# A change to a kernel

A Trainium2 kernel in raw Bass. Each change is traced through the code before it is run; then its result is given, and at the end why.

## The inputs

From the reference program:

~~~python
D_MODEL = 1024
BATCH = 1
SEQ = 256
DEPTH = 2
HEAD_DIM_A = 64
HEADS_PER_GROUP_A = 4
DIL_GROUPS = ((128, 1), (512, 4), (2048, 16))
N_HEADS_A = HEADS_PER_GROUP_A * len(DIL_GROUPS)
DA = N_HEADS_A * HEAD_DIM_A
DA_OUT = HEADS_PER_GROUP_A * HEAD_DIM_A
POOL_WINDOWS = (2, 4, 8, 16)
POOL_GROUP_DIM = 128
DB = POOL_GROUP_DIM * len(POOL_WINDOWS)
N_HEADS_C = 8
QK_NOPE = 64
QK_ROPE = 32
V_DIM = 64
Q_LORA = 384
KV_LORA = 256
DC = N_HEADS_C * V_DIM
ROPE_THETA = 10000.0
N_EXPERTS = 64
TOP_K = 8
N_GROUPS = 8
TOPK_GROUPS = 4
EXPERT_FF = 256
SHARED_FF = 256
ROUTED_SCALE = 2.5
MOE_BLOCK = 128
Q_BLOCK = 128
EPS = 1e-6
NEG = -1e30
N_IN = 3 * DA + DB + Q_LORA + KV_LORA + QK_ROPE + 3 * D_MODEL
kernel_name = 'hybrid_dilated_pool_mla_moe_adaln'
~~~

The reference program's inputs, by name, type and shape:

~~~text
x: float32 [1, 256, 1024]
c: float32 [1, 1024]
positions: int32 [1, 256]
ada_mix_w: float32 [2, 1024, 3072]
ada_mix_b: float32 [2, 3072]
norm_mix_g: float32 [2, 1024]
w_in: float32 [2, 1024, 6560]
pool_w: float32 [2, 4, 128, 128]
pool_scale: float32 [2, 512]
cq_norm_g: float32 [2, 384]
ckv_norm_g: float32 [2, 256]
w_uq: float32 [2, 384, 768]
w_ukv: float32 [2, 256, 1024]
w_oa: float32 [2, 256, 1024]
w_ob: float32 [2, 512, 1024]
w_oc: float32 [2, 512, 1024]
w_out: float32 [2, 1024, 1024]
ada_ffn_w: float32 [2, 1024, 3072]
ada_ffn_b: float32 [2, 3072]
norm_ffn_g: float32 [2, 1024]
router_w: float32 [2, 1024, 64]
router_bias: float32 [2, 64]
exp_w1: float32 [2, 64, 1024, 256]
exp_w3: float32 [2, 64, 1024, 256]
exp_w2: float32 [2, 64, 256, 1024]
sh_w1: float32 [2, 1024, 256]
sh_w3: float32 [2, 1024, 256]
sh_w2: float32 [2, 256, 1024]
final_g: float32 [1024]
~~~

## The kernel

This version passes the check below. Parts that the changes do not touch are left out, as marked.

~~~python
from contextlib import ExitStack
import math
import numpy as np
import concourse.bass as bass
import concourse.mybir as mybir
F32 = mybir.dt.float32
F32R = mybir.dt.float32r
BF16 = mybir.dt.bfloat16
I32 = mybir.dt.int32
ALU = mybir.AluOpType
ACT = mybir.ActivationFunctionType
AX_X = mybir.AxisListType.X
P = 128
D = 1024
KD = D // P
T = 256
TB = T // P
DEPTH = 2
DH = 64
HEADS_A = 12
DILATIONS = (1, 4, 16)
N_BACK = 128
DA = HEADS_A * DH
DB = 512
WINDOWS = (2, 4, 8, 16)
HEADS_C = 8
NOPE, ROPE = 64, 32
QK = NOPE + ROPE
Q_LORA, KV_LORA = 384, 256
JQ, JKV = Q_LORA // P, KV_LORA // P
DC = HEADS_C * DH
HEADS = HEADS_A + HEADS_C
NE = 64
FF = 256
GROUP = 8
TOPK_GROUPS = 4
ROUTED_SCALE = 2.5
EPS = 1e-6
NEG = -1e30
TAKEN = -3e38
SLOTS = 64
BATCH_ITEMS = 4
MAX_EXTRA = 40
ITEMS = NE + MAX_EXTRA
NOT_HERE = 512.0
NO_ITEM = 1024.0
W_SLOTS = 2
ADA_SLOTS = 2
ADA0_SLOTS = 8
RAW = 6
HI = ("hi_a", "hi_b", "hi_c")
LO = ("lo_a", "lo_b", "lo_c")
COL_QK, COL_V = 0, 2 * DA
COL_U = 3 * DA
COL_C = COL_U + DB
COL_KR = COL_C + Q_LORA + KV_LORA
COL_G = COL_KR + ROPE
W_LOADS = [("w_in", COL_U, 512), ("w_in", COL_C, 512), ("w_in", COL_C + 512, 160)]
# ... lines 59 to 62 left out
W_BRANCH_ROWS = (("w_oa", 0, 2), ("w_ob", 2, 4), ("w_oc", 6, 4))
W_AT = {}
for _n, _load in enumerate(W_LOADS):
    W_AT.setdefault(_load[:2], _n)
W_LANDED = []
for _n, _load in enumerate(W_LOADS):
    W_LANDED.append((W_LANDED[_n - W_SLOTS] if _n >= W_SLOTS else 0) + (48 if _load[0] == "w_o" else 16))
UNITS = [(pair, qb) for pair in range(HEADS // 2) for qb in range(TB)]
GATE_GROUPS = [(c, blk) for c in range(6) for blk in range(TB)]
class Count:
    def __init__(self, eng, sem):
        self.eng, self.sem, self.n = eng, sem, 0
    def inc(self, ins):
        self.n += 1
        ins.then_inc(self.sem, 1)
    def wait(self):
        self.eng.wait_ge(self.sem, self.n)
    def step(self, ins):
        self.inc(ins)
        self.wait()
def hybrid_trunk(nc, t, out):
    stack = ExitStack()
    with stack:
        def sb(name, shape, dt=F32, where=stack):
            return where.enter_context(nc.sbuf_tensor(name, shape, dt))
        def sem(name):
            return stack.enter_context(nc.semaphore(name))
        bank = [stack.enter_context(nc.psum_tensor(f"bank{i}", [P, 512], F32)) for i in range(8)]
        x = sb("x", [P, TB, D])
        ident = sb("ident", [P, P])
# ... lines 93 to 102 left out
        item_scratch = nc.dram_tensor("item_scratch", [ITEMS, T], BF16, kind="Internal").ap()
# ... lines 104 to 110 left out
        def ada_source(w, n):
            return w.rearrange("(p k) n -> p k n", k=KD)[:, n // 2, 1536 * (n % 2):1536 * (n % 2 + 1)]
        def ada_step(dve, ring, n, loaded, used):
            k, half = (n // 2) % KD, n % 2
            slots = len(loaded)
            dve.wait_ge(loaded[n % slots], 16 * (n // slots + 1))
            acc = ada_acc[:, 1536 * half:1536 * (half + 1)]
            if k == 0:
                ins = dve.tensor_scalar(acc, ring[:, n % slots], silu_c[:, 0:1], None, ALU.mult)
            else:
                dve.wait_ge(used, n - 1)
                ins = dve.scalar_tensor_tensor(acc, ring[:, n % slots], silu_c[:, k:k + 1], acc,
                                               ALU.mult, ALU.add)
            ins.then_inc(used, 1)
        with ExitStack() as scope, nc.Block() as block:
# ... lines 126 to 137 left out
            def _(sp):
                sp.dma_start(c_col[:], t["c"][0].rearrange("(p k) -> p k", k=KD)).then_inc(setup_dma, 16)
                sp.dma_start(pos_i[:], t["positions"][0].rearrange("(b p) -> p b", p=P),
                             allow_slow_non_contiguous=True).then_inc(setup_dma, 16)
                for n in range(2 * KD):
                    if n >= ADA0_SLOTS:
                        sp.wait_ge(ada0_used, n - ADA0_SLOTS + 1)
                    sp.dma_start(ada0_ring[:, n % ADA0_SLOTS], ada_source(t["ada_mix_w"][0], n)
                                 ).then_inc(ada0_loaded[n % ADA0_SLOTS], 16)
                sp.dma_start(x[:], t["x"][0].rearrange("(b p) d -> p b d", p=P)).then_inc(setup_dma, 16)
                sp.wait_ge(setup_dma, 48)
            @block.gpsimd
            def _(pool):
                pool.memset(ident[:], 0.0).then_inc(pool_setup, 1)
                pool.memset(ones[:], 1.0).then_inc(pool_setup, 1)
                pool.iota(diff[:], [[P, TB], [-1, T]], base=0, channel_multiplier=1).then_inc(pool_setup, 1)
# ... lines 154 to 170 left out
            def _(act):
                act.wait_ge(setup_dma, 32)
                act.activation(silu_c[:], c_col[:], ACT.Silu).then_inc(act_setup, 1)
                act.wait_ge(dve_setup, 2)
                act.activation(cos_sin[:], ang[:], ACT.Sin).then_inc(act_setup, 1)
# ... lines 176 to 200 left out
            def _(dve):
# ... lines 202 to 205 left out
                own.wait()
                dve.nop().then_inc(dve_setup, 1)
                dve.wait_ge(act_setup, 1)
                for n in range(2 * KD):
# ... lines 210 to 229 left out
        S = {}
        for n in names:
            S[n] = sem(n)
        w_loaded = [sem(f"w_loaded{i}") for i in range(W_SLOTS)]
# ... lines 234 to 236 left out
        def norm_act(act, own, squares):
            for blk in range(TB):
                own.inc(act.activation(squares, x[:, blk], ACT.Square, accum_out=small[:, blk:blk + 1]))
                own.wait()
            act.nop().then_inc(S["norm_act"], 1)
            act.wait_ge(S["norm_dve"], 1)
            act.activation(small[:, 4:6], small[:, 2:4], ACT.Sqrt).then_inc(S["norm_act"], 1)
        def norm_dve(dve, own):
            dve.wait_ge(S["norm_act"], 1)
            own.step(dve.tensor_scalar(small[:, 6:8], small[:, 0:2], 1.0 / D, EPS, ALU.mult, ALU.add))
            dve.reciprocal(small[:, 2:4], small[:, 6:8]).then_inc(S["norm_dve"], 1)
            dve.wait_ge(S["norm_act"], 2)
            own.step(dve.tensor_tensor(small[:, 8:10], small[:, 4:6], small[:, 4:6], ALU.mult))
            own.step(dve.tensor_tensor(small[:, 8:10], small[:, 8:10], small[:, 6:8], ALU.mult))
            own.step(dve.tensor_scalar(small[:, 8:10], small[:, 8:10], -0.5, 1.5, ALU.mult, ALU.add))
            own.step(dve.tensor_tensor(small[:, 4:6], small[:, 4:6], small[:, 8:10], ALU.mult))
        def turn_pe(pe, xn, banks):
            for k in range(KD):
                for blk in range(TB):
                    mm = pe.transpose(banks[k // 2][:, (k % 2) * T + blk * P:(k % 2) * T + blk * P + P],
                                      xn[:, blk, k::KD], ident[:])
                if k % 2:
                    mm.then_inc(S["turned_ready"], 1)
        def modulate_act(act, hT, banks, which):
            for k in range(KD):
                if k % 2 == 0:
                    act.wait_ge(S["turned_ready"], k // 2 + 1)
                mm = act.activation(hT[:, k], banks[k // 2][:, (k % 2) * T:(k % 2 + 1) * T], ACT.Identity,
                                    bias=mod_b[:, which, k:k + 1], scale=mod_a[:, which, k:k + 1])
            mm.then_inc(S["hT_ready"], 1)
# ... lines 267 to 279 left out
            def _(sp):
                sp.dma_start(final_g[:], t["final_g"].rearrange("(a d) -> a d", a=1).to_broadcast([P, D])
                             ).then_inc(S["final_in"], 16)
                for blk in range(TB):
                    sp.wait_ge(S["norm_ready"], blk + 1)
                    sp.dma_start(out[0, blk * P:(blk + 1) * P, :], y[:, blk]).then_inc(S["out_done"], 16)
                sp.wait_ge(S["out_done"], 16 * TB)
            @block.scalar
            def _(act):
                norm_act(act, Count(act, S["act_own"]), squares[:])
            @block.vector
            def _(dve):
                norm_dve(dve, Count(dve, S["dve_own"]))
                dve.wait_ge(S["final_in"], 16)
                for blk in range(TB):
                    dve.scalar_tensor_tensor(y[:, blk], x[:, blk], small[:, 4 + blk:5 + blk], final_g[:],
                                             ALU.mult, ALU.mult).then_inc(S["norm_ready"], 1)
def mixer_block(nc, t, layer, g, sb, block):
    S, bank, x, ident, ones = g["S"], g["bank"], g["x"], g["ident"], g["ones"]
    mask, rcount, cos_sin, silu_c = g["mask"], g["rcount"], g["cos_sin"], g["silu_c"]
    mod_a, mod_b, gate_ffn, small = g["mod_a"], g["mod_b"], g["gate_ffn"], g["small"]
    w_loaded, ada_loaded, ada_acc = g["w_loaded"], g["ada_loaded"], g["ada_acc"]
# ... lines 302 to 318 left out
    mix = qT_mix[:, :].rearrange("p (b d) -> p b d", b=TB)
# ... lines 320 to 322 left out
    mixT = kT_mixT[:, :].rearrange("p (k t) -> p k t", k=KD)
# ... lines 324 to 335 left out
    scaled = sb("scaled", [P, 3, 512])
# ... lines 337 to 347 left out
    N_SMALL = 10
    gate_bank = (6, 4)
    def w_view(n, rows, width):
        return wring[:, n % W_SLOTS, 0:rows * width].rearrange("p (r n) -> p r n", r=rows)
    first = [("T", W_AT["w_in", COL_U], 0, 2, uT[:, 0:2]), ("T", W_AT["w_in", COL_U], 256, 2, uT[:, 2:4]),
             ("C", W_AT["w_in", COL_C], 0, 2, 0), ("C", W_AT["w_in", COL_C], 256, 2, 2),
             ("C", W_AT["w_in", COL_C + 512], 0, 1, 4),
             ("N2", W_AT["w_in", COL_C + 512], 128, ROPE, q_y[:, :, HEADS_C * QK + NOPE:])]
    second = []
    for i in range(3):
        for half in range(2):
            second.append(("T", W_AT["w_in", COL_QK + 512 * i], 256 * half, 2,
                           qkT[:, 4 * i + 2 * half:4 * i + 2 * half + 2]))
    second += [("N", W_AT["w_in", COL_V], 0, (blk, 512), va[:, blk, 0:512]) for blk in range(TB)]
    second += [("N2", W_AT["w_in", COL_V + 512], 0, 256, va[:, :, 512:768])]
    second += [("Q", W_AT["w_uq", 0], 0, (blk, 512), q_y[:, blk, 0:512]) for blk in range(TB)]
    second += [("Q2", W_AT["w_uq", 0], 512, 256, q_y[:, :, 512:768])]
    second += [("K", W_AT["w_ukv", 0], 2 * h, 2, kcT[0:NOPE, 2 * h:2 * h + 2]) for h in range(4)]
    second += [("V", W_AT["w_ukv", 0], 0, blk, vc[:, blk]) for blk in range(TB)]
    gate_projections = [("G", W_AT["w_in", COL_G + 512 * c], 0, (blk, 512), tanh_g[:, blk, 512 * c:512 * c + 512])
             for c, blk in GATE_GROUPS]
    projections = first + second + gate_projections
    last_of_load = {p[1]: n for n, p in enumerate(projections)}
    def gates_at(u):
        n = len(GATE_GROUPS) - 1
        return range(u * n // 20, (u + 1) * n // 20) if u < 20 else range(0)
    def scales(pair):
        return DH ** -0.5 if pair < 6 else QK ** -0.5
    @block.sync
    def _(sp):
        loads = [(pool_w[:], t["pool_w"][layer].rearrange("g c d -> c g d")),
                 (pscale, t["pool_scale"][layer].rearrange("(g p) -> p g", p=P)),
                 (lat_g[:, 0:JQ], t["cq_norm_g"][layer].rearrange("(j p) -> p j", p=P)),
                 (lat_g[:, JQ:5], t["ckv_norm_g"][layer].rearrange("(j p) -> p j", p=P))]
        for i, kind in enumerate(("mix", "ffn")):
            bias = t[f"ada_{kind}_b"][layer]
            loads += [(g_col[i], t[f"norm_{kind}_g"][layer].rearrange("(p k) -> p k", k=KD)),
                      (shift_col[i], bias[0:D].rearrange("(p k) -> p k", k=KD)),
                      (scale_col[i], bias[D:2 * D].rearrange("(p k) -> p k", k=KD))]
        assert len(loads) == N_SMALL
        for dst, src in loads:
            sp.dma_start(dst, src, allow_slow_non_contiguous=True).then_inc(S["consts_in"], 16)
        for n, (src, col, width) in enumerate(W_LOADS):
            if n == 0:
                continue
            if n == 2:
                for i, kind in enumerate(("mix", "ffn")):
                    sp.dma_start(gates[i][:], t[f"ada_{kind}_b"][layer][2 * D:3 * D].rearrange("(a d) -> a d", a=1)
                                 .to_broadcast([P, D])).then_inc(S["gate_bias_in"], 16)
            if n >= W_SLOTS:
                held = n - W_SLOTS
                if held in last_of_load:
                    sp.wait_ge(S["proj_ready"], last_of_load[held] + 1)
                else:
                    sp.wait_ge(S["branch_ready"], TB * (held - W_AT["w_o", 0] + 1))
            if src == "w_o":
                for name, row, rows in W_BRANCH_ROWS:
                    sp.dma_start(w_view(n, 10, 512)[:, row:row + rows],
                                 t[name][layer][:, col:col + 512].rearrange("(j p) n -> p j n", p=P)
                                 ).then_inc(w_loaded[n % W_SLOTS], 16)
                continue
            w = t[src][layer]
            if src in ("w_in", "w_out"):
                dst = w_view(n, KD, width)
                sp.dma_start(dst, w[:, col:col + width].rearrange("(p k) n -> p k n", k=KD)
                             ).then_inc(w_loaded[n % W_SLOTS], 16)
            else:
                rows, width = w.shape[0] // P, w.shape[1]
                sp.dma_start(w_view(n, rows, width), w.rearrange("(j p) n -> p j n", p=P)
                             ).then_inc(w_loaded[n % W_SLOTS], 16)
    @block.scalar
    def _(act):
        own = Count(act, S["act_own"])
        def load_ada(n):
            src = t["ada_ffn_w"][layer] if n < 2 * KD else t["ada_mix_w"][next_layer]
            if n >= ADA_SLOTS:
                act.wait_ge(S["ada_used"], n - ADA_SLOTS + 1)
            act.dma_start(ada_ring[:, n % ADA_SLOTS], g["ada_source"](src, n % (2 * KD))
                          ).then_inc(ada_loaded[n % ADA_SLOTS], 16)
        next_layer = act.snap((layer + 1) % DEPTH)
        act.dma_start(w_view(0, KD, W_LOADS[0][2]), t["w_in"][layer][:, W_LOADS[0][1]:W_LOADS[0][1] + W_LOADS[0][2]]
                      .rearrange("(p k) n -> p k n", k=KD)).then_inc(w_loaded[0], 16)
        g["norm_act"](act, own, squares)
        act.wait_ge(S["mod_ready"], 1)
        g["modulate_act"](act, hT, bank[2:6], 0)
        for n in range(ADA_SLOTS):
            load_ada(n)
        def take_projection(n):
            kind, load, col, size, dst = projections[n]
            act.wait_ge(S["proj_ready"], n + 1)
            ps = bank[n % 2]
            if kind in ("T", "K"):
                rows = P if kind == "T" else NOPE
                ins = act.activation(dst, ps[0:rows, 0:size * T].rearrange("p (j t) -> p j t", j=size), ACT.Copy)
            elif kind == "C":
                src = ps[:, 0:size * T].rearrange("p (j t) -> p j t", j=size)
                act.activation(raw_c[:, dst:dst + size], src, ACT.Copy)
                ins = act.activation(sq_c[:, dst:dst + size], src, ACT.Square)
            elif kind in ("N2", "Q2"):
                ins = act.activation(dst, ps[:, 0:TB * size].rearrange("p (b n) -> p b n", b=TB), ACT.Copy)
            elif kind == "G":
                ins = act.activation(dst, ps[:], ACT.Tanh, scale=0.5)
            else:
                ins = act.activation(dst, ps[:], ACT.Copy)
            ins.then_inc(S["proj_taken"], 1)
            if n + ADA_SLOTS < 2 * KD:
                load_ada(n + ADA_SLOTS)
        for n in range(len(first)):
            take_projection(n)
        act.wait_ge(S["rstd_sq"], 1)
        act.activation(rstd[:, :, 0], rstd[:, :, 1], ACT.Sqrt).then_inc(S["rstd_sq"], 1)
        for n in range(len(first), len(first) + len(second)):
            if n == len(first) + 12:
                act.wait_ge(S["sums_ready"], 1)
            take_projection(n)
# ... lines 463 to 468 left out
        for i in range(5):
            act.wait_ge(S["qt_ready"], i + 1)
            src = bank[2 + i % 2][0:QK, :].rearrange("p (j t) -> p j t", j=2)
            if i < 4:
                ins = act.activation(qcT[:, 2 * i:2 * i + 2], src, ACT.Copy)
# ... lines 474 to 479 left out
        for u in range(len(UNITS) + 2):
# ... lines 481 to 494 left out
            if u >= 2:
                pair, qb = UNITS[u - 2]
                act.wait_ge(S["o_ready"], u - 1)
                act.activation(heads_o[:, qb, 2 * pair:2 * pair + 2],
                               bank[7][:, 0:2 * DH].rearrange("p (h e) -> p h e", h=2),
                               ACT.Copy).then_inc(S["o_taken"], 1)
        for qb in range(TB):
            act.wait_ge(S["coef_in"], qb + 1)
# ... lines 503 to 508 left out
        for i in range(4):
            act.wait_ge(S["mixt_ready"], i + 1)
            act.activation(mixT[:, 2 * i:2 * i + 2], bank[6 + i % 2][:].rearrange("p (j t) -> p j t", j=2),
                           ACT.Copy, scale=0.5).then_inc(S["mixt_taken"], 1)
    @block.vector
    def _(dve):
        own = Count(dve, S["dve_own"])
        def ada_steps(a, b):
            for n in range(a, b):
                g["ada_step"](dve, ada_ring, n, ada_loaded, S["ada_used"])
# ... lines 519 to 532 left out
        for blk in range(TB):
# ... lines 534 to 552 left out
        own.wait()
        dve.nop().then_inc(S["pooled_ready"], 1)
        ada_steps(2, 6)
        dve.wait_ge(S["sums_ready"], 1)
# ... lines 557 to 571 left out
        own.inc(dve.memset(q_y[:, :, HEADS_C * QK:HEADS_C * QK + NOPE], 0.0))
        dve.wait_ge(S["proj_taken"], len(first) + 12)
        for blk in range(TB):
            heads = q_y[:, blk].rearrange("p (h e) -> p h e", e=QK)
# ... lines 576 to 582 left out
            own.step(dve.tensor_tensor(x2, rope_t[:, 2], rope_t[:, 3], ALU.add))
        dve.nop().then_inc(S["rope_ready"], 1)
        take_sums(1)
        for u in range(len(UNITS) + 1):
# ... lines 587 to 609 left out
            if u >= 1:
                pair, qb = UNITS[u - 1]
                nk = P * (qb + 1)
                dve.wait_ge(S["pt_ready"], u)
# ... lines 614 to 618 left out
            if u < 2 * KD:
                ada_steps(2 * KD + u, 2 * KD + u + 1)
        dve.wait_ge(S["o_taken"], len(UNITS))
        for qb in range(TB):
            nm = neg_max[:, qb, 0:HEADS_A].rearrange("p (g h) -> p g h", g=3)
# ... lines 624 to 629 left out
            own.wait()
            dve.nop().then_inc(S["coef_in"], 1)
        for qb in range(TB):
            f = fac[:, 2 * qb].rearrange("p (g h) -> p g h", g=3)
            w = fac[:, 2 * qb + 1].rearrange("p (g h) -> p g h", g=3)
            dve.wait_ge(S["coef_out"], qb + 1)
            own.step(dve.tensor_tensor(w, f, den[:, qb, 0:HEADS_A].rearrange("p (g h) -> p g h", g=3), ALU.mult))
            own.step(dve.tensor_tensor(w[:, 0], w[:, 0], w[:, 1], ALU.add))
            own.step(dve.tensor_tensor(w[:, 0], w[:, 0], w[:, 2], ALU.add))
            own.inc(dve.reciprocal(w[:, 1], w[:, 0]))
            own.step(dve.reciprocal(den[:, qb, HEADS_A:], den[:, qb, HEADS_A:]))
            for grp in range(3):
                own.inc(dve.tensor_tensor(f[:, grp], f[:, grp], w[:, 1], ALU.mult))
            own.wait()
            own.inc(dve.tensor_tensor(heads_o[:, qb, 0:HEADS_A], heads_o[:, qb, 0:HEADS_A],
                                      fac[:, 2 * qb, :, None].to_broadcast([P, HEADS_A, DH]), ALU.mult))
            yc = y_nat[:, qb, 4 * DH:].rearrange("p (h e) -> p h e", e=DH)
            own.inc(dve.tensor_tensor(yc, heads_o[:, qb, HEADS_A:], den[:, qb, HEADS_A:, None].to_broadcast(
                [P, HEADS_C, DH]), ALU.mult))
            own.wait()
            ya = y_nat[:, qb, 0:4 * DH].rearrange("p (h e) -> p h e", e=DH)
            own.step(dve.tensor_tensor(ya, heads_o[:, qb, 0:4], heads_o[:, qb, 4:8], ALU.add))
            dve.tensor_tensor(ya, ya, heads_o[:, qb, 8:12], ALU.add).then_inc(S["y_ready"], 1)
        for n in range(2 * TB):
            half, blk = n // TB, n % TB
            dve.wait_ge(S["branch_ready"], n + 1)
            for br in range(3):
                own.inc(dve.scalar_tensor_tensor(
                    scaled[:, br], tanh_g[:, blk, D * br + 512 * half:D * br + 512 * (half + 1)], 1.0,
                    bank[3 * (n % 2) + br][:], ALU.add, ALU.mult))
            own.wait()
            dve.nop().then_inc(S["branch_taken"], 1)
            own.step(dve.tensor_tensor(scaled[:, 0], scaled[:, 0], scaled[:, 1], ALU.add))
            dst = mix[:, blk, 512 * half:512 * (half + 1)]
            own.step(dve.tensor_tensor(dst, scaled[:, 0], scaled[:, 2], ALU.add))
        dve.nop().then_inc(S["mix_ready"], 1)
        for n in range(2 * TB):
            half, blk = n // TB, n % TB
            dve.wait_ge(S["res_ready"], n + 1)
            cut = slice(512 * half, 512 * (half + 1))
            own.step(dve.tensor_tensor(scaled[:, 0], gate_mix[:, cut], bank[n][:], ALU.mult))
            own.step(dve.tensor_tensor(x[:, blk, cut], x[:, blk, cut], scaled[:, 0], ALU.add))
    @block.tensor
    def _(pe):
        def sum_columns():
            for part in range(2):
                for k in range(KD):
                    mm = pe.matmul(bank[0][:, part * KD + k:part * KD + k + 1],
                                   ada_acc[:, part * D + k:(part + 1) * D:KD], ones[:, 0:1], start=True, stop=True)
            mm.then_inc(S["ada_summed"], 1)
        def sum_gate(which):
            for half in range(2):
                mm = pe.matmul(bank[gate_bank[which] + half][:], ones[:, 0:P],
                               ada_acc[:, 2 * D + 512 * half:2 * D + 512 * (half + 1)], start=True, stop=True)
            mm.then_inc(S["gate_summed"], 1)
        sum_columns()
        pe.wait_ge(S["norm_ready"], TB)
        g["turn_pe"](pe, xn, bank[2:6])
        pe.wait_ge(S["hT_ready"], 1)
        def project(n):
            kind, load, col, size, dst = projections[n]
            ps = bank[n % 2]
            pe.wait_ge(w_loaded[load % W_SLOTS], W_LANDED[load])
            if n >= 2:
                pe.wait_ge(S["proj_taken"], n - 1)
            if kind in ("T", "C"):
                w = w_view(load, KD, W_LOADS[load][2])
                for j in range(size):
                    for k in range(KD):
                        mm = pe.matmul(ps[:, j * T:(j + 1) * T], w[:, k, col + P * j:col + P * (j + 1)], hT[:, k],
                                       start=(k == 0), stop=(k == KD - 1))
            elif kind in ("N", "G"):
                w = w_view(load, KD, W_LOADS[load][2])
                blk, width = size
                for k in range(KD):
                    mm = pe.matmul(ps[:, 0:width], hT[:, k, blk * P:(blk + 1) * P], w[:, k, col:col + width],
                                   start=(k == 0), stop=(k == KD - 1))
            elif kind == "N2":
                w = w_view(load, KD, W_LOADS[load][2])
                for blk in range(TB):
                    for k in range(KD):
                        mm = pe.matmul(ps[:, blk * size:(blk + 1) * size], hT[:, k, blk * P:(blk + 1) * P],
                                       w[:, k, col:col + size], start=(k == 0), stop=(k == KD - 1))
            elif kind in ("Q", "Q2"):
                w = w_view(load, JQ, HEADS_C * QK)
                for blk, width, at in ([(size[0], size[1], 0)] if kind == "Q"
                                       else [(b, size, b * size) for b in range(TB)]):
                    for j in range(JQ):
                        mm = pe.matmul(ps[:, at:at + width], latent[:, j, blk * P:(blk + 1) * P],
                                       w[:, j, col:col + width], start=(j == 0), stop=(j == JQ - 1))
            elif kind == "K":
                w = w_view(load, JKV, HEADS_C * P)
                for h in range(size):
                    for j in range(JKV):
# ... lines 724 to 753 left out
        pe.wait_ge(S["ada_used"], 2 * KD)
        pe.wait_ge(S["proj_taken"], len(first) + len(second))
        sum_columns()
        sum_gate(1)
# ... lines 758 to 772 left out
        for u in range(len(UNITS) + 2):
            if u < len(UNITS):
# ... lines 775 to 778 left out
                for h in range(2):
                    if pair < 6:
                        q = qkT[DH * h:DH * (h + 1), pair, qb * P:(qb + 1) * P]
                        k = qkT[DH * h:DH * (h + 1), 6 + pair, 0:nk]
                    else:
                        head = 2 * (pair - 6) + h
                        q, k = qcT[:, head, qb * P:(qb + 1) * P], kcT[:, head, 0:nk]
                    mm = pe.matmul(bank[2 + 2 * (u % 2) + h][:, 0:nk], q, k, start=True, stop=True)
                mm.then_inc(S["s_ready"], 1)
            for n in gates_at(u):
                project(gate_n + n)
            if 1 <= u <= len(UNITS):
                pair, qb = UNITS[u - 1]
                pe.wait_ge(S["p_ready"], u)
                if u >= 2:
                    pe.wait_ge(S["pt_taken"], u - 1)
                for h in range(2):
                    for kb in range(qb + 1):
                        cut = slice(h * T + kb * P, h * T + (kb + 1) * P)
                        mm = pe.transpose(bank[6][:, cut], p_sb[:, (u - 1) % 2, h, kb * P:(kb + 1) * P],
                                          ident[:])
                mm.then_inc(S["pt_ready"], 1)
            if u >= 2:
                pair, qb = UNITS[u - 2]
                pe.wait_ge(S["pt_taken"], u - 1)
                if u >= 3:
                    pe.wait_ge(S["o_taken"], u - 2)
                for h in range(2):
                    head = 2 * pair + h
                    for kb in range(qb + 1):
                        v = (va[:, kb, DH * head:DH * (head + 1)] if pair < 6
                             else vc[:, kb, DH * (head - HEADS_A):DH * (head - HEADS_A + 1)])
                        mm = pe.matmul(bank[7][:, h * DH:(h + 1) * DH], pt_sb[:, u % 2, h, kb * P:(kb + 1) * P],
                                       v, start=(kb == 0), stop=(kb == qb))
                mm.then_inc(S["o_ready"], 1)
        project(len(projections) - 1)
        pe.wait_ge(S["y_ready"], TB)
        for i in range(3):
            for j in range(2):
                for blk in range(TB):
                    mm = pe.transpose(bank[2 + i][:, j * T + blk * P:j * T + (blk + 1) * P],
                                      y_nat[:, blk, (2 * i + j) * P:(2 * i + j + 1) * P], ident[:])
            mm.then_inc(S["yt_ready"], 1)
        pe.wait_ge(S["proj_taken"], len(projections))
        pe.wait_ge(S["yt_taken"], 3)
        for n in range(2 * TB):
            half, blk = n // TB, n % TB
            if n >= 2:
                pe.wait_ge(S["branch_taken"], n - 1)
            load = W_AT["w_o", 512 * half]
            pe.wait_ge(w_loaded[load % W_SLOTS], W_LANDED[load])
            w = w_view(load, 10, 512)
            for br, (src, at) in enumerate(((yT, 0), (ybT, 0), (yT, 2))):
                _, row, rows = W_BRANCH_ROWS[br]
                for j in range(rows):
                    mm = pe.matmul(bank[3 * (n % 2) + br][:], src[:, at + j, blk * P:(blk + 1) * P],
                                   w[:, row + j], start=(j == 0), stop=(j == rows - 1))
            mm.then_inc(S["branch_ready"], 1)
        pe.wait_ge(S["mix_ready"], 1)
        for i in range(4):
            if i >= 2:
                pe.wait_ge(S["mixt_taken"], i - 1)
            for j in range(2):
                for blk in range(TB):
                    mm = pe.transpose(bank[6 + i % 2][:, j * T + blk * P:j * T + (blk + 1) * P],
                                      mix[:, blk, 2 * i + j::KD], ident[:])
            mm.then_inc(S["mixt_ready"], 1)
        pe.wait_ge(S["mixt_taken"], 4)
        for n in range(2 * TB):
            half, blk = n // TB, n % TB
            load = W_AT["w_out", 512 * half]
            pe.wait_ge(w_loaded[load % W_SLOTS], W_LANDED[load])
            w = w_view(load, KD, 512)
            for k in range(KD):
                mm = pe.matmul(bank[n][:], mixT[:, k, blk * P:(blk + 1) * P], w[:, k], start=(k == 0),
                               stop=(k == KD - 1))
            mm.then_inc(S["res_ready"], 1)
def experts_block(nc, t, layer, g, sb, block):
    S, bank, x, ident, ones = g["S"], g["bank"], g["x"], g["ident"], g["ones"]
    gate_ffn, small, raw_loaded = g["gate_ffn"], g["small"], g["raw_loaded"]
    scratch = g["item_scratch"]
    acc = [bank[n] for n in range(4)]
    up_bank, y_bank, gather_bank = bank[4], bank[5:7], bank[7]
    xn_hi = sb("xn_hi", [P, TB, D], F32R)
    xn_lo = sb("xn_lo", [P, TB, D], F32R)
    raw = sb("raw", [P, RAW, 2048])
    w_hi = sb("w_hi", [P, 3, 2048], F32R)
    w_lo = sb("w_lo", [P, 3, 2048], F32R)
    stage = sb("stage", [P, 2, KD, BATCH_ITEMS * SLOTS])
    xn = stage[:, 1].rearrange("p k (a s) -> p (k a s)", a=1).rearrange("p (b d) -> p b d", b=TB)
    hT = stage[:, 0]
    squares = hT.rearrange("p k s -> p (k s)")[:, 0:D]
    xg = sb("xg", [P, 2, KD, 2 * SLOTS], F32R)
    onehot = sb("onehot", [P, TB, BATCH_ITEMS, 2 * SLOTS], F32R)
    pos_rows = sb("pos_rows", [P, 2, BATCH_ITEMS, T], BF16)
    spread = sb("spread", [P, T], F32R)
    t_half = sb("t_half", [SLOTS, 512])
    up_sum = sb("up_sum", [SLOTS, 512])
    silu_sb = sb("silu_sb", [SLOTS, FF])
    g_sb = sb("g_sb", [SLOTS, FF])
    gT = sb("gT", [P, 2, 2 * SLOTS], F32R)
    y_h = sb("y_h", [P, D], F32R)
    y_l = sb("y_l", [P, D], F32R)
    w_slot = sb("w_slot", [P, 2, BATCH_ITEMS])
    router_w = sb("router_w_sb", [P, KD, NE])
    bias_row = sb("bias_row", [P, NE])
    scores = sb("scores", [P, TB, NE])
    sel = sb("sel", [P, TB, NE])
    chosen = sb("chosen", [P, TB, NE])
    weight = sb("weight", [P, TB, NE])
# ... lines 889 to 891 left out
    earlier = sb("earlier", [P, 8, 8])
# ... lines 893 to 912 left out
    shared_gT = sb("shared_gT", [P, 2, T])
    scaled = shared_g[:].rearrange("p b f -> p (b f)")
    gather_at = ((bank[7], bank[4], bank[5], bank[6]), (bank[7], bank[6], bank[7]))
    shared_at = [Item(None, 1).raw_slot(c) for c in range(3)]
    scratch_rows = scratch.rearrange("(b i) t -> b (i t)", i=BATCH_ITEMS)
    def piece(c, buf):
        if c < 2:
            return buf.rearrange("p (m k f) -> p m k f", m=2, k=4)
        return buf.rearrange("p (j n) -> p j n", j=2)
    @block.sync
    def _(sp):
        def load_piece(c, slot, w1, w3, w2):
            dst = piece(c, raw[:, slot])
            if c < 2:
                for m, w in enumerate((w1, w3)):
                    sp.dma_start(dst[:, m], w.rearrange("(p k) f -> p k f", k=KD)[:, 4 * c:4 * c + 4]
                                 ).then_inc(raw_loaded[slot], 16)
            else:
                for j in range(2):
                    sp.dma_start(dst[:, j], w2[j * P:(j + 1) * P, :]).then_inc(raw_loaded[slot], 16)
        w1s, w3s, w2s = (t[f"exp_w{i}"].rearrange("l e a b -> (l e) a b") for i in (1, 3, 2))
        def load(c, i, e):
            if not i.early:
                sp.wait_ge(S[LO[c]], i.val(2, -2))
            n = layer * NE + e
            load_piece(c, i.raw_slot(c), w1s[n], w3s[n], w2s[n])
# ... lines 939 to 954 left out
        load(2, Item(None, 1, early=True), 1)
# ... lines 956 to 968 left out
        def expert(n):
            return sp.value_load(extra_e[0:1, bass.ds(n, 1)], min_val=0, max_val=NE - 1)
# ... lines 971 to 980 left out
    def has(last, u, ahead):
        return not last or u + ahead < BATCH_ITEMS
    def stage_of(par, nxt, off):
        which, v = (par, nxt)[off // BATCH_ITEMS], off % BATCH_ITEMS
        return stage[:, bass.ds(which, 1), :, v * SLOTS:(v + 1) * SLOTS].rearrange("p a k s -> p (a k) s")
    def lo_half(eng, i, c, h):
        eng.wait_ge(S[HI[c]], i.val(2, h + 1))
        cut = slice(1024 * h, 1024 * (h + 1))
        eng.tensor_tensor(w_lo[:, c, cut], raw[:, i.raw_slot(c), cut], w_hi[:, c, cut].bitcast(F32),
                          ALU.subtract).then_inc(S[LO[c]], 1)
    @block.gpsimd
    def _(pool):
        own = Count(pool, S["pool_own"])
# ... lines 994 to 998 left out
        own.inc(pool.affine_select(out=earlier[:], in_=earlier[:], compare_op=ALU.is_gt, fill=0.0, base=0,
                                   pattern=[[1, 8], [-1, 8]], channel_multiplier=0))
        own.inc(pool.affine_select(out=earlier_e[:], in_=earlier_e[:], compare_op=ALU.is_gt, fill=0.0, base=0,
                                   pattern=[[1, NE]], channel_multiplier=-1))
        own.wait()
        def xg_high(i, src, batch_done):
            waited_apart(pool, S["pool_own"])
            pool.wait_ge(S["gather_taken"], batch_done)
            if not i.early:
                pool.wait_ge(S["b_free"], i.val(1, -1))
            pool.tensor_copy(xg[:, i.parity, :, 0:SLOTS], src).then_inc(S["xg_hi"], 1)
            pool.wait_ge(S["xg_hi"], i.val(1, 1))
        def xg_low(i, src):
            pool.tensor_tensor(xg[:, i.parity, :, SLOTS:], src, xg[:, i.parity, :, 0:SLOTS].bitcast(F32),
                               ALU.subtract).then_inc(S["xg_lo"], 1)
# ... lines 1014 to 1037 left out
        own = Count(act, S["act_own"])
        def hi_half(i, c, h):
            if h == 0:
                act.wait_ge(raw_loaded[i.raw_slot(c)], i.uses_val(32))
                if c == 2 and not i.first:
                    act.wait_ge(S["down_done"], i.val(2, 1))
                elif not i.first:
                    act.wait_ge(S[("a_free", "b_free")[c]], i.val(1, 0))
            cut = slice(1024 * h, 1024 * (h + 1))
            act.activation(w_hi[:, c, cut], raw[:, i.raw_slot(c), cut], ACT.Copy).then_inc(S[HI[c]], 1)
        def take_gather(ready, pair, to, at=gather_bank):
            act.wait_ge(S["gather_ready"], ready)
            waited_apart(act, S["sig_ready"])
            for j in range(2):
                k = 2 * pair + j
                ins = act.activation(to[:, k], at[:, j * 256:(j + 1) * 256].rearrange(
                    "p (a s) -> p a s", a=1), ACT.Identity, bias=g["mod_b"][:, 1, k:k + 1],
                    scale=g["mod_a"][:, 1, k:k + 1])
            ins.then_inc(S["gather_taken"], 1)
        def t_and_silu(i, between=None):
            act.wait_ge(S["b_free"], i.val(1, 1))
            act.activation(t_half[:], up_bank[SLOTS:P, :], ACT.Copy).then_inc(S["t_done"], 1)
            if between:
                between()
            act.wait_ge(S["added"], i.val(1, 1))
            act.activation(silu_sb[:], up_sum[:, 0:FF], ACT.Silu).then_inc(S["silu_done"], 1)
        def take_pair(b, u, par, nxt, last):
            if last:
                return
            if u == 1:
                act.wait_ge(S["xg_lo"], b * BATCH_ITEMS + BATCH_ITEMS)
            to = stage[:, bass.ds(par if u else nxt, 1)].rearrange("p a k s -> p k a s")
            take_gather(b * 4 + (8 + u), (u + 3) % 4, to)
        def gt_high(i):
            act.wait_ge(S["gt_ready"], i.val(1, 1))
            if not i.first:
                act.wait_ge(S["down_done"], i.val(2, 1))
            act.activation(gT[:, :, 0:SLOTS], y_bank[0][:, 0:2 * SLOTS].rearrange("p (j s) -> p j s", j=2),
                           ACT.Copy).then_inc(S["gt_hi"], 1)
# ... lines 1077 to 1110 left out
        for blk in range(TB):
# ... lines 1112 to 1117 left out
        for blk in range(TB):
# ... lines 1119 to 1149 left out
    def _(dve):
        own = Count(dve, S["dve_own"])
        def add_halves(i):
            dve.wait_ge(S["t_done"], i.val(1, 1))
            if not i.first:
                dve.wait_ge(S["mul_done"], i.val(1, 0))
            dve.tensor_tensor(up_sum[:], up_bank[0:SLOTS, :], t_half[:], ALU.add).then_inc(S["added"], 1)
        def multiply(i):
            dve.wait_ge(S["silu_done"], i.val(1, 1))
            if not i.first:
                dve.wait_ge(S["gt_ready"], i.val(1, 0))
            dve.tensor_tensor(g_sb[:], silu_sb[:], up_sum[:, FF:], ALU.mult).then_inc(S["mul_done"], 1)
        def gt_low(i):
            dve.wait_ge(S["gt_hi"], i.val(1, 1))
            dve.tensor_tensor(gT[:, :, SLOTS:], y_bank[0][:, 0:2 * SLOTS].rearrange("p (j s) -> p j s", j=2),
                              gT[:, :, 0:SLOTS].bitcast(F32), ALU.subtract).then_inc(S["gt_lo"], 1)
        def make_onehots(columns):
            for blk in range(TB):
                ins = dve.tensor_tensor(onehot[:, blk], slot_id[:, None, :].to_broadcast([P, BATCH_ITEMS, 2 * SLOTS]),
                                        item_pos[:, blk, columns, None].to_broadcast([P, BATCH_ITEMS, 2 * SLOTS]),
                                        ALU.is_equal)
            ins.then_inc(S["onehot_made"], 1)
        def take_wslot(b1):
            dve.wait_ge(S["wslot_ready"], b1)
            dve.tensor_reduce(w_slot[:, 1], gather_bank[:, 0:2 * BATCH_ITEMS].rearrange("p (i c) -> p i c", c=2),
                              AX_X, ALU.add).then_inc(S["wslot_made"], 1)
        def move_wslot(b1):
            dve.wait_ge(S["wslot_made"], b1)
            dve.tensor_copy(w_slot[:, 0], w_slot[:, 1]).then_inc(S["wslot_moved"], 1)
        def batch(b, last=False):
            par = dve.snap(b % 2)
            for u in range(BATCH_ITEMS):
# ... lines 1182 to 1214 left out
                if has(last, u, 3):
                    lo_half(dve, i.next(3), 1, 0)
        dve.nop().then_inc(S["s_made"], 1)
        dve.nop().then_inc(S["y_lo"], 2)
        g["norm_dve"](dve, own)
        for blk in range(TB):
            dve.tensor_scalar(xn[:, blk], x[:, blk], small[:, 4 + blk:5 + blk], None,
                              ALU.mult).then_inc(S["norm_ready"], 1)
        for blk in range(TB):
# ... lines 1224 to 1235 left out
        for blk in range(TB):
# ... lines 1237 to 1240 left out
        for blk in range(TB):
# ... lines 1242 to 1258 left out
            own.step(dve.tensor_scalar(weight[:, blk], weight[:, blk], sums[:, blk, 1:2], ROUTED_SCALE,
                                       ALU.mult, ALU.mult))
        dve.nop().then_inc(S["sel_ready"], 1)
        dve.wait_ge(S["selt_ready"], 1)
        own.step(dve.tensor_copy(maskT_wT[:], bank[7][0:NE, :].rearrange("p (m t) -> p m t", m=2)))
# ... lines 1264 to 1273 left out
        own.step(dve.memset(shift[:, 0:NE], 0.0))
        dve.nop().then_inc(S["counts_made"], 1)
        dve.wait_ge(S["counts_summed"], 1)
        own.step(dve.tensor_copy(extra[:, 3:4], bank[7][0:NE, 0:1]))
# ... lines 1278 to 1288 left out
        own.step(dve.tensor_scalar(extra_b[0:1, 0:1], extra_b[0:1, 1:2], 2, None, ALU.arith_shift_right))
        dve.nop().then_inc(S["counts_made"], 1)
        for blk in range(TB):
            dve.wait_ge(S["shared_act"], blk + 1)
# ... lines 1293 to 1298 left out
        own.wait()
        dve.nop().then_inc(S["extra_in"], 1)
        pos = up_bank[:, 0:TB * P].rearrange("p (b i) -> p b i", b=TB)[:, :, 0:ITEMS]
        wts = up_bank[:, TB * P:2 * TB * P].rearrange("p (b i) -> p b i", b=TB)[:, :, 0:ITEMS]
# ... lines 1303 to 1305 left out
        own.step(dve.tensor_scalar(item_rows[:], y_bank[0][0:ITEMS, 0:T], NO_ITEM, 256.0, ALU.add, ALU.min))
        dve.nop().then_inc(S["tables_ready"], 1)
        make_onehots(slice(0, BATCH_ITEMS))
        for c in range(3):
# ... lines 1310 to 1333 left out
        for blk in range(TB):
# ... lines 1335 to 1339 left out
    def _(pe):
        def up(i, c):
# ... lines 1342 to 1346 left out
            for kk in range(4):
# ... lines 1348 to 1350 left out
                for w in (w_hi, w_lo):
                    mm = pe.matmul(up_bank[:], xg[:, i.parity, k], piece(c, w[:, c])[:, :, kk],
                                   start=(k == 0 and w is w_hi), stop=(k == KD - 1 and w is w_lo))
            mm.then_inc(S["a_free" if c == 0 else "b_free"], 1)
        def down(i):
            pe.wait_ge(S["gt_lo"], i.val(1, 1))
            pe.wait_ge(S["lo_c"], i.val(2, 2))
            for half in range(2):
                for j in range(2):
                    for w in (w_hi, w_lo):
                        mm = pe.matmul(y_bank[half][:], gT[:, j], piece(2, w[:, 2])[:, j, 512 * half:512 * half + 512],
                                       start=(j == 0 and w is w_hi), stop=(j == 1 and w is w_lo))
                mm.then_inc(S["down_done"], 1)
        def scatter(i):
            pe.wait_ge(S["s_made"], i.val(1, 2))
            pe.wait_ge(S["y_lo"], i.val(2, 4))
            for blk in range(TB):
                for half in range(2):
                    for y in (y_h, y_l):
                        mm = pe.matmul(acc[2 * blk + half][:], spread[:, blk * P:(blk + 1) * P],
                                       y[:, 512 * half:512 * half + 512], start=False, stop=False,
                                       skip_group_check=True)
            mm.then_inc(S["scatter_done"], 1)
        def turn_g(i):
            waited_apart(pe, S["logits_ready"])
            pe.wait_ge(S["mul_done"], i.val(1, 1))
            for j in range(2):
                mm = pe.transpose(y_bank[0][:, j * SLOTS:(j + 1) * SLOTS], g_sb[:, j * P:(j + 1) * P],
                                  ident[0:SLOTS, 0:SLOTS])
            mm.then_inc(S["gt_ready"], 1)
        def shared_down(blk):
            for half in range(2):
                for j in range(2):
                    mm = pe.matmul(acc[2 * blk + half][:], shared_gT[:, j, blk * P:(blk + 1) * P],
                                   piece(2, raw[:, shared_at[2]])[:, j, 512 * half:512 * half + 512], start=(j == 0),
                                   stop=False, skip_group_check=True)
            return mm
        def gather(pair, to=gather_bank):
            for j in range(2):
                k = 2 * pair + j
                for blk in range(TB):
                    for xs in (xn_hi, xn_lo):
                        mm = pe.matmul(to[:, 256 * j:256 * (j + 1)], xs[:, blk, k::KD],
                                       onehot[:, blk, :, 0:SLOTS],
                                       start=(blk == 0 and xs is xn_hi), stop=(blk == TB - 1 and xs is xn_lo))
            mm.then_inc(S["gather_ready"], 1)
        def slot_weights(taken, column):
            pe.wait_ge(S["gather_taken"], taken)
            for it in range(BATCH_ITEMS):
                for blk in range(TB):
                    mm = pe.matmul(gather_bank[:, 2 * it:2 * it + 2],
                                   onehot[:, blk, it], item_w[:, blk, column(it)],
                                   start=(blk == 0), stop=(blk == TB - 1))
            mm.then_inc(S["wslot_ready"], 1)
        def batch(b, last=False):
            for u in range(BATCH_ITEMS):
# ... lines 1407 to 1421 left out
                if u == 1 and not last:
                    pe.wait_ge(S["onehot_made"], b + 3)
                    pe.wait_ge(S["wslot_made"], b + 2)
                    gather(0)
        pe.nop().then_inc(S["down_done"], 1)
        pe.nop().then_inc(S["scatter_done"], 1)
        pe.wait_ge(S["norm_ready"], TB)
        g["turn_pe"](pe, xn, bank[4:8])
        pe.wait_ge(S["hT_ready"], 1)
        pe.wait_ge(S["router_in"], 32)
        for blk in range(TB):
# ... lines 1433 to 1436 left out
        def shared_up(blk, c):
            pe.wait_ge(raw_loaded[shared_at[c]], 32)
            for kk in range(4):
                k = 4 * c + kk
                mm = pe.matmul(bank[4 + blk][:], hT[:, k, blk * P:(blk + 1) * P],
                               piece(c, raw[:, shared_at[c]])[:, :, kk], start=(k == 0), stop=(k == KD - 1))
            return mm
# ... lines 1444 to 1446 left out
        for m, src in enumerate((chosen, weight)):
# ... lines 1448 to 1460 left out
        for blk in range(TB):
# ... lines 1462 to 1464 left out
        for blk in range(TB):
# ... lines 1466 to 1473 left out
        for blk in range(TB):
# ... lines 1475 to 1505 left out
        pe.wait_ge(S["scatter_done"], batches * 4 + (NE + 1))
        pe.nop().then_inc(S["acc_ready"], 1)
def waited_apart(eng, sem):
    eng.wait_ge(sem, 1)
class Item:
    def __init__(self, b, off, early=False):
        self.b, self.off = b, off
        self.early = early
        self.first = b is None and off == 0
    def val(self, a, c):
        return a * self.off + c if self.b is None else self.b * (BATCH_ITEMS * a) + (a * self.off + c)
    def next(self, n=1):
        return Item(self.b, self.off + n)
    @property
    def parity(self):
        return self.off % 2
    def raw_slot(self, c):
        return 3 * self.parity + c if c < 2 else 5 - 3 * self.parity
    def uses_val(self, a):
        n = self.off // 2 + 1 + self.parity
        return a * n if self.b is None else self.b * (BATCH_ITEMS // 2 * a) + a * n
_INS = ["x", "c", "positions", "ada_mix_w", "ada_mix_b", "norm_mix_g", "w_in", "pool_w", "pool_scale",
# ... lines 1528 to 1530 left out
def kernel(**inputs):
# ... lines 1532 to 1535 left out
    for name in _INS:
        a = np.ascontiguousarray(inputs[name])
        arrays[f"in_{name}"] = a
        tensors[name] = nc.dram_tensor(f"in_{name}", a.shape, mybir.dt.from_np(a.dtype), kind="ExternalInput").ap()
    out = nc.dram_tensor("out_y", (1, T, D), F32, kind="ExternalOutput").ap()
# ... lines 1541 to 1544 left out
~~~

## The check

Each version is built for the chip and then run in the instruction-level simulator with its race detector on. The run must end, and the outputs must be finite and agree with the reference within bounds. A version can fail by a data race, a semaphore race, a deadlock, NaN or inf, wrong values, a read of memory that it has not written, or a refusal by the build. The simulator fills memory that was never written with NaN and refuses most reads of bytes that still belong to an earlier tile.

## Change 1, to the kernel above

~~~diff
--- before.py
+++ after.py
@@ -408,9 +408,9 @@
                 continue
             w = t[src][layer]
             if src in ("w_in", "w_out"):
-                dst = w_view(n, KD, width)
-                sp.dma_start(dst, w[:, col:col + width].rearrange("(p k) n -> p k n", k=KD)
-                             ).then_inc(w_loaded[n % W_SLOTS], 16)
+                rows = w[:, col:col + width].rearrange("(p k) n -> p k n" if src == "w_in" else "(k p) n -> p k n",
+                                                       k=KD)
+                sp.dma_start(w_view(n, KD, width), rows).then_inc(w_loaded[n % W_SLOTS], 16)
             else:
                 rows, width = w.shape[0] // P, w.shape[1]
                 sp.dma_start(w_view(n, rows, width), w.rearrange("(j p) n -> p j n", p=P)
@@ -660,9 +660,9 @@
             own.wait()
             dve.nop().then_inc(S["branch_taken"], 1)
             own.step(dve.tensor_tensor(scaled[:, 0], scaled[:, 0], scaled[:, 1], ALU.add))
-            dst = mix[:, blk, 512 * half:512 * (half + 1)]
-            own.step(dve.tensor_tensor(dst, scaled[:, 0], scaled[:, 2], ALU.add))
-        dve.nop().then_inc(S["mix_ready"], 1)
+            dve.tensor_tensor(mix[:, blk, 512 * half:512 * (half + 1)], scaled[:, 0], scaled[:, 2], ALU.add
+                              ).then_inc(S["mix_ready"], 1)
+            dve.wait_ge(S["mix_ready"], n + 1)
         for n in range(2 * TB):
             half, blk = n // TB, n % TB
             dve.wait_ge(S["res_ready"], n + 1)
@@ -834,25 +834,32 @@
                     mm = pe.matmul(bank[3 * (n % 2) + br][:], src[:, at + j, blk * P:(blk + 1) * P],
                                    w[:, row + j], start=(j == 0), stop=(j == rows - 1))
             mm.then_inc(S["branch_ready"], 1)
-        pe.wait_ge(S["mix_ready"], 1)
-        for i in range(4):
-            if i >= 2:
-                pe.wait_ge(S["mixt_taken"], i - 1)
-            for j in range(2):
-                for blk in range(TB):
-                    mm = pe.transpose(bank[6 + i % 2][:, j * T + blk * P:j * T + (blk + 1) * P],
-                                      mix[:, blk, 2 * i + j::KD], ident[:])
-            mm.then_inc(S["mixt_ready"], 1)
-        pe.wait_ge(S["mixt_taken"], 4)
-        for n in range(2 * TB):
-            half, blk = n // TB, n % TB
-            load = W_AT["w_out", 512 * half]
-            pe.wait_ge(w_loaded[load % W_SLOTS], W_LANDED[load])
-            w = w_view(load, KD, 512)
-            for k in range(KD):
-                mm = pe.matmul(bank[n][:], mixT[:, k, blk * P:(blk + 1) * P], w[:, k], start=(k == 0),
-                               stop=(k == KD - 1))
-            mm.then_inc(S["res_ready"], 1)
+        for part in range(2):
+            pe.wait_ge(S["mix_ready"], TB * (part + 1))
+            for i in (2 * part, 2 * part + 1):
+                if i == 0:
+                    pe.wait_ge(S["o_taken"], len(UNITS))
+                if i >= 2:
+                    pe.wait_ge(S["mixt_taken"], i - 1)
+                for j in range(2):
+                    for blk in range(TB):
+                        k = 2 * i + j
+                        mm = pe.transpose(bank[6 + i % 2][:, j * T + blk * P:j * T + (blk + 1) * P],
+                                          mix[:, blk, k * P:(k + 1) * P], ident[:])
+                mm.then_inc(S["mixt_ready"], 1)
+            pe.wait_ge(S["mixt_taken"], 2 * part + 2)
+            for n in range(2 * TB):
+                half, blk = n // TB, n % TB
+                if part == 0:
+                    pe.wait_ge(S["branch_taken"], 3 + n // 3)
+                load = W_AT["w_out", 512 * half]
+                pe.wait_ge(w_loaded[load % W_SLOTS], W_LANDED[load])
+                w = w_view(load, KD, 512)
+                for k in range(4 * part, 4 * part + 4):
+                    mm = pe.matmul(bank[n][:], mixT[:, k, blk * P:(blk + 1) * P], w[:, k], start=(k == 0),
+                                   stop=(k == KD - 1))
+                if part == 1:
+                    mm.then_inc(S["res_ready"], 1)
 def experts_block(nc, t, layer, g, sb, block):
     S, bank, x, ident, ones = g["S"], g["bank"], g["x"], g["ident"], g["ones"]
     gate_ffn, small, raw_loaded = g["gate_ffn"], g["small"], g["raw_loaded"]
~~~

### Trace

1. The hunks in order.
- Hunk 1, SP: the `w_out` source view becomes `"(k p) n -> p k n"`. `w_in` keeps `"(p k) n -> p k n"`. The destination is still `w_view(n, KD, width)` and the increment still `w_loaded[n % W_SLOTS]` by 16.
- Hunk 2, DVE: each of the four mix adds increments `mix_ready` itself, then `dve.wait_ge(S["mix_ready"], n + 1)`. The `own.step` and the final nop go.
- Hunk 3, PE: the transposes and output matmuls split into two parts. It touches `mix`, `mixT`, banks 6 and 7, banks 0 to 3, `mix_ready`, `o_taken`, `mixt_ready`, `mixt_taken`, `branch_taken`, `w_loaded` and `res_ready`.

2. Do the contraction indices still agree? The transpose input is `mix[:, blk, k * P:(k + 1) * P]`, so partition p of `mixT[:, k]` holds feature 128k + p. The weight view puts row 128k + p at `w[p, k]`. For k=0, p=5 both are feature 5; for k=3, p=5 both are 389; for k=7, p=127 both are 1023. ACT writes `mixT[:, 2 * i:2 * i + 2]` from `j * T + blk * P`, and `k = 2 * i + j`, so pair i=3 fills 6 and 7. Both sides moved together. `w_in` still takes the (p k) view, which pairs with `xn[:, blk, k::KD]` in `turn_pe`, untouched. The last dim of the DMA remains a contiguous run of 512 fp32 values, with 128 partitions outermost.

3. Is the right half of `mix` written before part 0 reads it? DVE has `half, blk = n // TB, n % TB`: n=0 writes block 0 columns 0..511, n=1 block 1 columns 0..511, n=2 and n=3 columns 512..1023. Part 0 waits for 2 and reads k=0..3, columns 0..511 of both blocks. Part 1 waits for 4 and reads k=4..7, columns 512..1023. The increments sit on the adds themselves and come from one engine, each add waited before the next, so 2 can only mean n=0 and n=1. While PE reads columns 0..511, DVE may write 512..1023: disjoint bytes.

4. Does removing `own.step` expose `scaled`? At n=1 DVE rewrites `scaled[:, 0]` to `scaled[:, 2]`, which the n=0 add read. `dve.wait_ge(S["mix_ready"], 1)` lies between, and the increment fires on completion. At n=3 the wait is for 4, before the residual loop writes `scaled[:, 0]`. `own.n` counts only its own increments, so its later waits match.

5. Are banks 6 and 7 free at the now earlier transposes? Bank 6 last held the P transposes. At u=21 PE executed `pe.wait_ge(S["pt_taken"], u - 1)`, value 20, all units. Bank 7 last held unit 19's output; ACT's read increments `o_taken`, and the added wait is for `len(UNITS)` = 20. For i=2 (bank 6) the wait is `mixt_taken` 1, for i=3 (bank 7) it is 2; in fact part 0 already waited for 2. ACT's loop still waits `i + 1` on `mixt_ready`, and the four increments come in order 1, 2, 3, 4.

6. Can the part 0 output matmuls hit a bank DVE still reads? Branch n uses banks `3 * (n % 2) + br`: n=0 and 2 take 0, 1, 2; n=1 and 3 take 3, 4, 5. The wait is `3 + n // 3`.
- n=0: bank 0, wait 3. DVE's third `branch_taken` follows `own.wait()` after the n=2 reads.
- n=1: bank 1, wait 3. n=2: bank 2, wait 3. Same readers, finished.
- n=3: bank 3, wait 4, after the branch n=3 reads of 3, 4, 5.
While DVE reads 3 to 5 for n=3, PE may write 0 to 2. The Trainium skill's PSUM page puts collisions at bank × quadrant, so separate banks do not collide. ACT may read 7 or 6 meanwhile, and PE is then either on the other one or waiting.

7. Do the accumulators survive the split? Part 0 issues k=0..3 into bank n with `start=(k == 0)`, true once per bank. Part 1 issues k=4..7 with start false, and stop only at k=7. Between them lie starts in other output banks and transposes into 6 and 7. The PSUM page says a first matmul clears bits only over the bank it writes, so the written bits of banks 0 to 3 stay set. No branch matmul follows part 0: the whole branch loop was issued earlier. DVE reads bank n only after `res_ready` n + 1, incremented in part 1 on that bank's k=7 matmul; the groups never are read half done.

8. Could ACT's earlier write of `mixT` overwrite live data? `kT_mixT` shares bytes with a key tensor; its alias lines are left out, and the name points to keys for the score matmuls. Those, and all branch matmuls, precede `mixt_ready` on PE, and MATMULs complete in program order on that engine. What DVE still reads in branch n=2 and n=3 is `tanh_g`, `scaled` and banks, all under different names from `kT_mixT`. In part 1, ACT writes `mixT` k=4..7 while PE's part 0 matmuls read only k=0..3; `mixt_taken` 4 precedes the reads of 4..7.

9. Do both weight slots stay valid through part 1? `w_out` halves 0 and 1 are separate loads, both now read twice. Any load after them would take the `branch_ready` arm for a held `w_out` with a value of 6, while only 4 increments exist, so none can follow in code that runs. `w_loaded` has reached `W_LANDED[load]` and repeated waits hold. The SP waits for the slots are `branch_ready` 2 and 4, both increments issued ahead of part 0.

10. Is there a cycle? PE part 0 waits for DVE n=0..3, which needs only `branch_ready` up to 4, already issued. PE waits for ACT's copies, which need `mixt_ready` and no DVE event of this stage. DVE's residual loop waits for `res_ready`, while PE part 1 waits only for `mix_ready` 4, reached before that loop. No cycle forms. `mix_ready` now ends at 4 instead of 1; the per-block clearing lies in left-out lines, and other semaphores such as `branch_ready` end at 4 too.

11. Weighing: the feature order changes only the fp32 summation order, a rounding-sized effect. The riskiest new access is the part 0 write of banks 0 to 3 while DVE finishes the branches; `pe.wait_ge(S["branch_taken"], 3 + n // 3)` closes it exactly. No fault stands, so a pass is the forecast.

Verdict before the run: it passes the check (chance of passing: 93 in 100).

### Result

The version passed the check.

## Why change 1 passed

A near version failed with a data race:

~~~text
PsumBankConflict: PSUM bank conflict (core 0): PE WRITE(bank0) and the earlier DVE READ(bank0) both use PSUM bank 0, partitions 0-31, and nothing orders them: the earlier instruction is DVE instruction #348 and engine PE is only synchronized with DVE instructions through #347.
[cut]
~~~

From that version to this one:

~~~diff
--- before.py
+++ after.py
@@ -851,6 +851,6 @@
             for n in range(2 * TB):
                 half, blk = n // TB, n % TB
-                if part == 0 and n >= 2:
-                    pe.wait_ge(S["branch_taken"], n + 1)
+                if part == 0:
+                    pe.wait_ge(S["branch_taken"], 3 + n // 3)
                 load = W_AT["w_out", 512 * half]
                 pe.wait_ge(w_loaded[load % W_SLOTS], W_LANDED[load])
~~~

The place where it could most easily have broken is part 0 of the output matmuls. They write `bank[n]` for n = 0 to 3, while the vector engine may still be reading the branch sums.

Branch n sits in `bank[3 * (n % 2) + br]`, so branch 2 occupies banks 0, 1 and 2, and branch 3 occupies banks 3, 4 and 5. Part 0 starts after `mix_ready` reaches 2, which proves only that branches 0 and 1 are finished. `pe.wait_ge(S["branch_taken"], 3 + n // 3)` covers the rest. It gives 3 for n = 0, 1, 2 and 4 for n = 3. The third `branch_taken` follows `own.wait()` after branch 2's three reads.

The near version waited only under `if part == 0 and n >= 2`, with values 3 and 4. Outputs 0 and 1 had no such wait. Its message names that gap: a PE write of bank 0 against a vector read of bank 0 in instruction #348, with PE synchronized only through #347. Likely #347 is branch 1's final add, which raises `mix_ready` to 2, and #348 is branch 2's first `scalar_tensor_tensor`.

The deciding rule is in the message and on the Trainium skill's PSUM page: two engines on one bank and quadrant must be ordered. The race on bank 1, for output 1, is not run separately.

The trace in hindsight. The forecast was right. Step 6 decided it: it matched each output bank to its branch reader and recounted the waits as 3, 3, 3, 4. Step 8 leaned on left-out alias lines of `kT_mixT` and guessed from the name. Step 9 needs the load order in left-out lines, and step 10 leaves the clearing of `mix_ready` between blocks unseen. The simulator pass shows no race, deadlock or wrong value from these three in that run; it settles nothing about the chip.

To carry over. When matmuls are moved ahead of another engine's last reads, map each output bank to the latest reader of that bank and check that a wait before the first write covers it, including the first loop trips.
